# A change to a kernel

A Trainium2 kernel in raw Bass. Each change is traced through the code before it is run; then its result is given, and at the end why.

## The inputs

From the reference program:

~~~python
D_MODEL = 1024
BATCH = 1
SEQ = 512
DEPTH = 1
MLA_HEADS = 8
MLA_NOPE = 64
MLA_ROPE = 32
MLA_V = 64
MLA_Q_LORA = 512
MLA_KV_LORA = 256
DIL_HEADS = 8
DIL_HEAD_DIM = 64
DIL_PATTERNS = ((128, 1), (512, 4), (2048, 16))
DIL_WIDTH = DIL_HEADS * DIL_HEAD_DIM
MIX_WIDTH = MLA_HEADS * MLA_V + DIL_WIDTH
IN_COLS = MLA_Q_LORA + MLA_KV_LORA + MLA_ROPE + 3 * DIL_WIDTH
SPLITS = (MLA_Q_LORA,
          MLA_Q_LORA + MLA_KV_LORA,
          MLA_Q_LORA + MLA_KV_LORA + MLA_ROPE,
          MLA_Q_LORA + MLA_KV_LORA + MLA_ROPE + DIL_WIDTH,
          MLA_Q_LORA + MLA_KV_LORA + MLA_ROPE + 2 * DIL_WIDTH)
D_FF = 2816
CONV_WIDTH = 3
ROPE_THETA = 10000.0
EPS = 1e-6
Q_BLOCK = 128
NEG_INF = -1e30
DEPTH_2 = 2
MIX_WIDTH_2 = D_MODEL
DA_WIDTH = MIX_WIDTH_2 // 2
SC_WIDTH = MIX_WIDTH_2 // 4
LRU_WIDTH = MIX_WIDTH_2 - DA_WIDTH - SC_WIDTH
DA_HEAD_DIM = 64
DA_HEADS = DA_WIDTH // (2 * DA_HEAD_DIM)
NUM_BUCKETS = 32
MAX_DISTANCE = 128
SUBLN_EPS = 1e-5
SC_KERNEL = 3
def setup_inputs(seed=0):
    out = dict(first_inputs(seed))
    for name, value in second_inputs(seed + 1).items():
        if name != "x":
            out[name + "_2"] = value
    return out
def setup_inputs(seed=0):
    import zlib
    import numpy as np
    out = dict(_drawn_inputs(seed))
    spreads = {}
    factors = {'g_mix_norm': 5.883,
     'g_q_lat': 8.0,
     'g_kv_lat': 3.434,
     'g_mla_q_nope': 8.0,
     'g_mla_q_pe': 8.0,
     'g_mla_k_nope': 8.0,
     'g_mla_k_pe': 8.0,
     'g_dil_q': 8.0,
     'g_dil_k': 8.0,
     'b_conv': 4.054,
     'ffn1_norm_2': 4.244,
     'lam_k1_2': 5.199,
     'lam_k2_2': 8.0,
     'subln_gain_2': 20.081,
     'lru_conv_b_2': 113.392,
     'lru_ba_2': 200.0,
     'lru_bx_2': 200.0,
     'ffn2_norm_2': 6.284,
     'final_norm_2': 20.871,
     'lru_wa_2': 28.008,
     'lru_lambda_2': 25.312,
     'lru_conv_w_2': 8.0,
     'lru_wx_2': 8.0}
    for name, (base, spread) in spreads.items():
        noise = np.random.default_rng([zlib.crc32(name.encode()), seed]).standard_normal(out[name].shape)
        drawn = base * np.exp(spread * noise) if base else spread * noise
        out[name] = __import__('jax').numpy.asarray(drawn.astype(out[name].dtype))
    for name, factor in factors.items():
        out[name] = (out[name] * factor).astype(out[name].dtype)
    return out
~~~

## The kernel

This version passes the check below. Parts that the changes do not touch are left out, as marked.

~~~python
from contextlib import ExitStack
import math
import numpy as np
import concourse.bass as bass
from concourse import mybir
from concourse.alu_op_type import AluOpType as ALU
ACT = mybir.ActivationFunctionType
F32 = mybir.dt.float32
F32R = mybir.dt.float32r
I32 = mybir.dt.int32
P = 128
S = 512
# ... lines 13 to 70 left out
    at, n = {}, 0
# ... lines 72 to 74 left out
        at[name] = n
# ... lines 76 to 78 left out
    at, n = {}, 0
# ... lines 80 to 82 left out
        at[name] = n
        n += w
    return at, n
COL, NCOL = column_plan()
LCOL, NLCOL = layer_plan()
CONST = {name: n * P for n, name in enumerate(("ident", "ones", "perm64", "permq"))}
QAT = {3: (0, 0, 0), 2: (1, 0, 512), 0: (1, 384, 896), 1: (2, 0, 1024)}
KAT = {0: (0, 0, 0), 1: (1, 0, 512), 3: (1, 384, 896), 2: (2, 0, 1024)}
Q_ORDER = (3, 2, 0, 1)
# ... lines 92 to 94 left out
MAP_ROWS = {(0, 0): ((3, 1), slice(1, 4, 2)), (0, 1): ((3,), slice(3, 4)), (1, 0): ((2, 0), slice(0, 3, 2)), (1, 1): ((1, 2, 0), slice(0, 3))}
PACKED = 1280
# ... lines 97 to 107 left out
    def inc(self, kind, *step, by=1):
        if kind not in self.sems:
            self.sems[kind] = self.ctx.enter_context(self.nc.semaphore("s_" + kind))
        self.count[kind] = self.count.get(kind, 0) + by
        if self.built:
            assert self.value[step] == (kind, self.count[kind]), (kind, step)
        else:
            assert step not in self.value, step
            self.value[step] = (kind, self.count[kind])
        return self.sems[kind], by
    def land(self, kind, *step):
        return self.inc(kind, *step, by=16)
    def at(self, *step):
        if not self.built:
            return None, 0
        kind, v = self.value[step]
        return self.sems[kind], v
# ... lines 125 to 129 left out
def build(nc, wstream, ada_in, x_in, pos_in, cols_in, layer_in, const_in, strip_in, bucket_in, rel_in, lru_in, y_out):
    scratch = nc.dram_tensor("bias_by_distance", (8, 640), F32, kind="Internal").ap()
    strips_dram = nc.dram_tensor("bias_strips", (8, P, S), F32, kind="Internal").ap()
    with ExitStack() as ctx:
        sig = Signals(nc, ctx)
        inc, land, at = sig.inc, sig.land, sig.at
# ... lines 136 to 151 left out
        def region(name, tile, shape, dt=F32):
            return place(name, shape, dt, big + int(tile * TILE))
# ... lines 154 to 161 left out
        sel = place("sel", [P, 250])
# ... lines 163 to 168 left out
        stat = [place(f"stat{s}", [P, 16]) for s in range(4)]
        ps = ctx.enter_context(nc.psum_tensor("ps", [P, 8, S], F32))
        early = region("early", 0, [P, ADA_EARLY, UB, P])
        c32 = region("c32", 33.25, [P, DT, 32])
        part = [region(f"part{i}", 42 + 0.5 * i, [P, 2 * P]) for i in range(4)]
        lat_hi, lat_lo = region("lat_hi", 0, [P, 4, S], F32R), region("lat_lo", 4, [P, 4, S], F32R)
        zq, zk = region("zq", 0, [P, 4, S]), region("zk", 4, [P, 4, S])
        kpe = region("kpe", 8, [P, S])
        qn, qp, kn = region("qn", 17, [P, 4, S]), region("qp", 21, [P, 2, S]), region("kn", 4, [P, 4, S])
        qt, kt_ = region("qt", 9, [P, 8, S]), region("kt", 17, [P, 8, S])
        mla_out = [(region(f"mla_hi{i}", 9 + 2 * i, [P, S], F32R), region(f"mla_lo{i}", 10 + 2 * i, [P, S], F32R)) for i in range(4)]
        vt, zv = region("vt", 25, [P, 4, S]), region("zv", 17, [P, 4, S])
        sin_dil, cos_dq, cos_dk = (region(name, 29 + n, [P, S]) for n, name in enumerate(("sin_dil", "cos_dq", "cos_dk")))
        strip_row = region("strip_row", 32, [P, S])
        kv_hi, kv_lo = region("kv_hi", 33, [P, 2, S], F32R), region("kv_lo", 35, [P, 2, S], F32R)
        angles = [region("angle_dil", 34, [P, S]), region("angle_mla", 35, [P, S])]
        pos_i, rel = region("pos_i", 36, [1, S], I32), region("rel", 33, [32, 8])
        sin_mla, cos_q, cos_k = (region(name, 37 + n, [P, S]) for n, name in enumerate(("sin_mla", "cos_q", "cos_k")))
        onehot, dist = region("onehot", 38, [32, 2 * 640]), region("dist", 25, [8, 640])
        E = [region(f"E{s}", 33 + 2.5 * s, [P, PACKED]) for s in range(2)]
# ... lines 189 to 194 stand in the diff
        otok1, newton = region("otok1", 8, [P, S]), region("newton", 23, [17, S])
        turn_by = {"q": region("turn_q", 41, [P, P]), "k": region("turn_k", 41.25, [P, P])}
        up_hi, up_lo = region("up_hi", 33, [P, UB, P], F32R), region("up_lo", 37, [P, UB, P], F32R)
        def hi_of(u):
            return up_hi if u == N_UP else whi[u % 2]
        def lo_of(u):
            return up_lo if u == N_UP else wlo[u % 2]
        def by_heads(w):
            return w[:].rearrange("p b n -> p (b n)").rearrange("p (k e n) -> p k e n", k=2, e=2)
        def of_heads(w):
            return w[:].rearrange("p b n -> p (b n)").rearrange("p (k h e d) -> p k h e d", k=2, h=8, e=2)
        SEL_Z, SEL_P, SEL_PE, SEL_LQ, SEL_LKV, ROW_R, ROW_ONE = 0, 34, 55, 72, 89, 217, 233
        TURN_GAIN = own[:, 4:6]
        KV_EPS, Q_EPS = own[0:10, 1:2], own[0:17, 2:3]
        def acc(a):
            return (sq if a >= 20 else tmp[2:4])[BY_DVE.index(a) % 2]
        def stat_pair(p, e):
            return stat[2 * (1 - p % 2) + e]
        def row_r(p):
            return sel[:, ROW_R + 8 * (p % 2):ROW_R + 8 * (p % 2) + 8]
        def by_tile(w):
            return w[:, 0:12, :].rearrange("p (k t) n -> p k (t n)", k=4)
        def of_queries(w, lo, n):
            return w[:].rearrange("p (k h) n -> p k h n", k=4)[:, :, :, lo:lo + n]
        QUERY_PARTS = ((0, 256, 0, 64), (256, 384, 64, 32))
        z2 = region("z2", 0, [P, FT, S])
        EE = [[region(f"EE{h}{m}", 22 + 5 * h + 2.5 * m, [P, PACKED]) for m in range(2)] for h in range(2)]
        PT2 = region("PTT", 32, [P, PACKED])
        vtok2 = region("vtok2", 34.5, [P, 4, P])
        strip2 = [[region(f"strip{h}{m}", 35.5 + 2 * h + m, [P, S]) for m in range(2)] for h in range(2)]
        otok = tmp[0]
        W = [region(f"W{n}", 39.5 + n, [P, S]) for n in range(4)] + [tmp[3]]
        def C(name, w=P):
            return const[:, CONST[name]:CONST[name] + w]
# ... lines 229 to 232 left out
        def bank(b, m=P, n=S, lo=0):
            return ps[lo:lo + m, b, 0:n]
# ... lines 235 to 242 left out
        def ffn_gain(f, j):
            if f == "c":
                return col("ffn1_0", j)
            return lcol(int(f[1]), "mix" if f[0] == "1" else "next", j)
# ... lines 247 to 251 left out
        def tiny(h, n):
            at_ = 28 * (h % 2) + 4 * n
            return sel[:, at_:at_ + 4]
# ... lines 255 to 258 left out
        KEYS = [("kn", j) for j in range(4)]
# ... lines 260 to 263 left out
        SUMS_AFTER = {("qn", 1): 8, ("qn", 2): 9, ("kn", 2): 10}
# ... lines 265 to 270 left out
        def source(t):
# ... lines 272 to 276 left out
            if kind in ("qn", "kn"):
                return (qn if kind == "qn" else kn)[:, n, :], P, None, None, None
            return (zq if n < 4 else zk)[:, n % 4, :], P, None, cos_dq if n < 4 else cos_dk, sin_dil
        def pe_program(pe):
# ... lines 281 to 296 left out
            def total(b, key):
                pe.matmul(bank(b), C("ones"), rstd[:], start=True, stop=True).then_inc(*inc("total", "total", key))
            def total_last(key, last):
                pe.wait_ge(*at("added", key, DT - 2))
                pe.wait_ge(*at(last, 3))
                pe.matmul(bank(6), C("ones"), rstd[:], start=True, stop=False)
                pe.wait_ge(*at("x_sq", key, DT - 1))
                pe.matmul(bank(6), C("ones"), sq[1][:], start=False, stop=True).then_inc(*inc("total", "total", key))
            def ada_rows(a):
# ... lines 306 to 309 left out
                for kt in range(DT):
                    g = 32 * (kt % 4)
                    ins = pe.matmul(ps[g:g + 32, ROW_BANK[k % 2], 0:2 * P], c32[:, kt, :], early[:, a, 2 * kt:2 * kt + 2, :].rearrange("p b n -> p (b n)"),
# ... lines 313 to 339 left out
            pe.matmul(bank(1), C("ones")[0:1, :], tmp[1][0:1, :], start=True, stop=True).then_inc(*inc("pos", "pos"))
# ... lines 341 to 379 left out
            pe.matmul(ps[0:8, 1, 0:128], rel[:], onehot[:, 512:640], start=True, stop=True).then_inc(*inc("dist_mm", "dist_mm"))
# ... lines 381 to 388 left out
            pe.wait_ge(*at("sel"))
# ... lines 390 to 428 left out
            def statistics(t):
                n = NORMED.index(t)
                pe.wait_ge(*at("tile", t))
                if t == "pe":
                    ins = pe.matmul(bank(3), sel[0:96, SEL_PE:SEL_PE + P], sq[n % 2][0:96, :], start=False, stop=False)
                elif t[0] == "qn":
                    w = SEL_Z + 16 - 2 * t[1]
                    ins = pe.matmul(bank(3), sel[:, w:w + P], sq[n % 2][:], start=False, stop=False)
                elif t[0] == "qp":
                    w = SEL_P + 4 - 4 * t[1]
                    ins = pe.matmul(bank(3), sel[:, w:w + P], sq[n % 2][:], start=False, stop=(t[1] == 1))
                elif t[0] == "kn":
                    w = SEL_Z + 16 - 2 * t[1]
                    ins = pe.matmul(bank(2), sel[:, w:w + P], sq[n % 2][:], start=False, stop=(t[1] == 3))
                else:
                    w = SEL_Z + 16 - 2 * t[1]
                    pe.wait_ge(*at("sin", ("qp", 0)))
                    ins = pe.matmul(bank(7), sel[:, w:w + P], sq[n % 2][:], start=(t[1] == 0), stop=(t[1] == 7))
                ins.then_inc(*inc("stat", "stat", t))
            def turn(t):
# ... lines 449 to 454 left out
                elif t[0] == "qp":
# ... lines 456 to 458 left out
            def scale(t, b, *free):
                for step in free:
# ... lines 461 to 464 left out
                elif t == "pe":
                    pe.wait_ge(*at("r", "q"))
                    ins = pe.matmul(bank(b, 96), rows_4[:, 192:288], r_of["q"][:], start=True, stop=True)
                elif t[0] == "qn":
                    ins = pe.matmul(bank(b), rows[:, P * t[1]:P * t[1] + P], r_of["q"][:], start=True, stop=True)
                elif t[0] == "qp":
                    ins = pe.matmul(bank(b), rows_4[:, P * t[1]:P * t[1] + P], r_of["q"][:], start=True, stop=True)
                elif t[0] == "kn":
# ... lines 473 to 478 left out
            def head_scores(h, *free):
                for step in free:
                    pe.wait_ge(*at(*step))
                pe.wait_ge(*at("head", ("kn", h // 2)))
                pe.wait_ge(*at("k_pe"))
                if h > 0:
                    pe.wait_ge(*at("top", h - 1))
                for i in Q_ORDER:
                    b, off, _ = QAT[i]
                    ins = pe.matmul(ps[:, b, off:off + P * (i + 1)], qt[0:96, h, P * i:P * (i + 1)], kt_[0:96, h, 0:P * (i + 1)], start=True, stop=True)
                ins.then_inc(*inc("scores", "scores", h))
            def pair_scores(p, step):
                if step == 0:
                    pe.wait_ge(*at("head", ("z", p - 4)))
                    pe.wait_ge(*at("head", ("z", p)))
# ... lines 494 to 496 left out
                for e, i in MAP_STEP[step]:
                    b, off = MAP_AT[e, i]
                    lo, w = 64 * e, P * (i + 1)
                    ins = pe.matmul(ps[:, b, off:off + w], zq[lo:lo + 64, p - 4, P * i:w], zk[lo:lo + 64, p - 4, 0:w], start=True, stop=True)
                ins.then_inc(*inc("scores", "pair_scores", p, step))
            def head_values(h):
                pe.wait_ge(*(at("values_ok", h // 2) if h < 8 else at("tile", ("z", 8 + (h - 8) // 2))))
                if h:
                    pe.wait_ge(*at("turned", h - 1, 1))
                src = vt[:, h // 2, :] if h < 8 else zv[:, (h - 8) // 2, :]
                for j in range(4):
                    ins = pe.transpose(ps[:, 4, P * j:P * (j + 1)], src[:, P * j:P * (j + 1)], C("ident"))
# ... lines 509 to 515 stand in the diff
                    elif b == 1 and h % 2 == 0:
                        pe.wait_ge(*at("vtok", h))
                    else:
                        pe.wait_ge(*(at("turned", h - 1, 2 - b) if h else at("head", ("kn", 2))))
                    for j in range(4):
                        if KAT[j][0] == b:
                            for i in range(j, 4):
# ... lines 523 to 557 stand in the diff
                    pe.wait_ge(*at("lo", u))
                for step in free:
                    pe.wait_ge(*at(*step))
                for kt in range(4 * half, 4 * half + 4):
                    ins = mm3(bank(b), u % 2, kt * 2 + m, P, ahi[:, kt, :], alo[:, kt, :], kt == 0, kt == DT - 1)
                if half:
                    ins.then_inc(*(inc("unit", "unit", u) if m else inc("tile_mm", "z_mm", j)))
            product("pe")
# ... lines 566 to 568 left out
            for n, t in enumerate(PROJECTED):
# ... lines 570 to 582 left out
                if t == ("v", 2):
                    scale(("qn", 1), 0, ("head", "pe"))
                    scale(("qn", 2), 1, ("head", ("qn", 0)))
            z_half(0, 0, 6, ("sin", ("qp", 1)))
            scale(("qn", 3), 0, ("head", ("qn", 1)))
            scale(("qp", 0), 1, ("head", ("qn", 2)))
            z_half(0, 1, 6)
            scale(("qp", 1), 0, ("head", ("qn", 3)))
            statistics(("z", 0))
            scale("rms", 1, ("head", ("qp", 0)))
            scale(("kn", 0), 3)
            z_half(1, 0, 6, ("moved", ("z", 0)))
            scale(("kn", 1), 5, ("tile", ("v", 2)))
            z_half(1, 1, 6)
            scale(("kn", 2), 3, ("head", ("kn", 0)))
            scale(("kn", 3), 5, ("head", ("kn", 1)))
            head_scores(0, ("values_ok", 3), ("head", ("qp", 1)))
            statistics(("z", 1))
# ... lines 601 to 608 stand in the diff
                z_half(h + 2, 1, 6)
                if h:
                    head_turn(h, (2,))
                else:
                    head_turn(h, (0, 1))
                if h < 7:
                    head_scores(h + 1)
                if h == 0:
                    head_turn(h, (2,))
                if h < 6:
                    statistics(("z", h + 2))
                elif h == 6:
# ... lines 621 to 634 stand in the diff
            pair_scores(4, 1)
            z_half(11, 1, 6)
            scale(("z", 5), 7, ("head", ("z", 1)))
            def wo_part(c, kts):
                u = N_WO + c // 4
                if kts[0] == 0:
                    pe.wait_ge(*at("lo", u))
                    pe.wait_ge(*(at("x_part", c - 1) if c else at("tile", ("z", 11))))
                    pe.wait_ge(*at("out_lo", 3))
# ... lines 644 to 647 left out
            def wo_rest(c, kts, *free):
                u = N_WO + 2 + c // 4
                pe.wait_ge(*at("lo", u))
                for step in free:
# ... lines 652 to 656 left out
            for p in range(4, 8):
# ... lines 658 to 661 left out
                if p < 6:
                    scale(("z", p - 2), 7, ("head", ("z", p + 1)))
# ... lines 664 to 669 left out
                else:
                    wo_rest(0, (0, 1, 2), ("pair_top", 7, 1), ("out_lo", 6))
                wo_part(c + 1, (0, 1))
                head_turn(2 * p + 1, (0, 1))
                if p < 6:
                    scale(("z", p + 2), 7, ("head", ("z", p - 2)))
                wo_part(c + 1, (2, 3))
                head_turn(2 * p + 1, (2,))
                pair_mix(p)
# ... lines 679 to 685 left out
            for c in range(4):
                wo_rest(c, (3,), ("out_lo", 7))
            for c in range(4, 8):
                wo_rest(c, range(4), {4: ("turned", HEADS - 1, 2), 5: ("turned", HEADS - 1, 1), 6: ("out_lo", 7), 7: ("head", ("z", 7))}[c])
# ... lines 690 to 734 left out
            def layer(l):
# ... lines 736 to 760 left out
                def scores(h, step):
# ... lines 762 to 771 left out
                    ins.then_inc(*inc("scores", "scores2", l, h, step))
# ... lines 773 to 779 left out
                def turn(h, banks, *free):
                    for step in free:
                        pe.wait_ge(*at(*step))
                    for b in banks:
                        pe.wait_ge(*(at("turned2", l, h, 0) if b == 2 else at("prob2", l, h)))
                        for j in range(4):
                            if KAT[j][0] == b:
                                for i in range(j, 4):
                                    src, to = QAT[i][2] + P * j, KAT[j][1] + P * (i - j)
                                    ins = pe.transpose(ps[:, (3, 4, 3)[b], to:to + P], EE[h % 2][0][:, src:src + P], C("ident"))
                        ins.then_inc(*inc("turn", "turn2", l, h, b))
                def mix(h):
# ... lines 792 to 794 left out
                    for i in range(4):
                        if i < 3:
                            pe.wait_ge(*at("turned2", l, h, i))
                        for j in range(i + 1):
                            src = KAT[j][2] + P * (i - j)
                            ins = pe.matmul(ps[:, 5, P * i:P * (i + 1)], PT2[:, src:src + P], vtok2[:, j, :], start=(j == 0), stop=(j == i))
                    ins.then_inc(*inc("mix", "mix2", l, h))
                def features(h):
                    pe.wait_ge(*at("otok", l, h))
                    for i in range(4):
                        ins = pe.transpose(ps[:, 5, P * i:P * (i + 1)], otok[:, P * i:P * (i + 1)], C("ident"))
                    ins.then_inc(*inc("features", "features", l, h))
# ... lines 807 to 914 left out
        def act_program(act):
            def split(u):
                act.wait_ge(*at("raw", AT[UNITS[u]]))
                if u == N_UP:
                    act.wait_ge(*at("pair_mix", 7))
                elif u >= 2:
                    act.wait_ge(*at("unit", u - 2))
                act.activation(hi_of(u)[:], raw[AT[UNITS[u]] % 2][:], ACT.Copy).then_inc(*inc("hi", "hi", u))
# ... lines 923 to 929 left out
            def residual(name, gain, sum_key, banks_done, j0=0):
                for m in range(2 if gain else 0):
                    j = j0 + m
                    act.wait_ge(*at(name, j))
                    if gain:
                        if j == 0 and banks_done:
                            act.wait_ge(*at(*banks_done))
                        act.activation(ahi[:, j, :], x[:, j, :], ACT.Copy, scale=gain(j)).then_inc(*inc("a_hi", "a_hi", sum_key, j))
# ... lines 938 to 970 left out
            def ada_copy(a):
                k = EARLY.index(a)
                act.wait_ge(*at("ada_rows", a))
                act.activation(part[k % 4][:], ps[:, ROW_BANK[k % 2], 0:2 * P], ACT.Copy).then_inc(*inc("ada_copy", "ada_copy", a))
# ... lines 975 to 1026 left out
            def latent(kind, j, b, hi, gain, u=None):
                if u is not None:
                    act.wait_ge(*at("unit", u))
                act.activation(hi[:, j, :], bank(b), ACT.Copy, scale=col(gain, j)).then_inc(*inc("lat_hi", "lat_hi", kind, j))
# ... lines 1031 to 1045 left out
            def split_queries(g):
# ... lines 1047 to 1049 left out
                for n, (a, b, lo, w) in enumerate(QUERY_PARTS):
                    act.activation(by_tile(whi[u % 2])[:, :, a:b].rearrange("p k (h d) -> p k h d", h=4),
                                   of_queries(raw[AT["qb", g] % 2], lo, w), ACT.Copy).then_inc(*inc("hi", *(("hi", u) if n else ("hi_q", u))))
# ... lines 1053 to 1056 left out
            def squares(t, rows, b):
                n = NORMED.index(t)
                if n >= 2:
                    act.wait_ge(*at("stat", NORMED[n - 2]))
# ... lines 1061 to 1063 left out
            def projected(t):
                b = projected_bank(t)
                act.wait_ge(*(at("unit", UNIT_ENDS[t]) if t in UNIT_ENDS else at("tile_mm", t)))
                if t[0] == "v":
                    act.activation(vt[:, t[1], :], bank(b), ACT.Copy).then_inc(*inc("tile", "tile", t))
                else:
                    tile, rows, _, _, _ = source(t)
                    act.activation(tile, bank(b, rows), ACT.Copy)
                    squares(t, rows, b)
            def z_out(j, b):
                u = UNIT["z", 6 + j - j % 2]
                act.wait_ge(*(at("unit", u) if j % 2 else at("z_mm", j)))
                if j < 8:
                    act.activation((zq if j < 4 else zk)[:, j % 4, :], bank(b), ACT.Copy)
# ... lines 1078 to 1082 left out
                    for r in range(4):
                        w, to = slice(32 * r, 32 * r + 32), 32 * (r ^ 1)
                        ins = act.activation(tmp[n % 2][to:to + 32, :], ps[w, b, :], ACT.Copy, scale=TURN_GAIN[w, j // 4:j // 4 + 1])
                    ins.then_inc(*inc("moved", "moved", ("z", j)))
                else:
                    act.activation(zv[:, j - 8, :], bank(b), ACT.Copy).then_inc(*inc("tile", "tile", ("z", j)))
            def head_seed(kind, b, n, bias):
                out = seed_of[kind]
                act.wait_ge(*at("r_clear", kind))
                act.wait_ge(*at("stat", {"q": ("qp", 1), "kv": ("kn", 3), "z": ("z", 7)}[kind]))
                act.activation(out[0:n, :], ps[0:n, b, :], ACT.Ln, bias=bias).then_inc(*inc("head_seed", "head_log", kind))
                act.wait_ge(*at("head_log", kind))
                act.activation(out[0:n, :], out[0:n, :], ACT.Exp, scale=-0.5).then_inc(*inc("head_seed", "head_seed", kind))
            def split_kv():
                act.wait_ge(*at("raw", AT["kvb", 0]))
                act.wait_ge(*at("unit", N_KVB - 2))
                for kt in range(2):
                    for e in range(2):
                        act.activation(by_heads(whi[N_KVB % 2])[:, kt, e, :].rearrange("p (h d) -> p h d", h=8),
                                       of_heads(raw[AT["kvb", 0] % 2])[:, kt, :, e, :], ACT.Copy).then_inc(*inc("hi", *(("hi", N_KVB) if kt and e else ("hi_kv", kt, e))))
            for t in PROJECTED:
# ... lines 1104 to 1108 left out
                if t == ("kn", 0):
                    act.wait_ge(*at("own"))
                    head_seed("q", 3, 17, Q_EPS)
                if t == ("kn", 1):
# ... lines 1113 to 1116 left out
            z_out(1, 6)
            def head_exp(h):
                act.wait_ge(*at("top", h))
                st, e = stat[h % 2], E[h % 2]
                for i in Q_ORDER:
                    w = slice(QAT[i][2], QAT[i][2] + P * (i + 1))
                    ins = act.activation(e[:, w], e[:, w], ACT.Exp, bias=st[:, 4 + i:5 + i], accum_out=st[:, 8 + i:9 + i])
                ins.then_inc(*inc("exp", "exp", h))
# ... lines 1125 to 1143 stand in the diff
                    st, maps = stat_pair(p, e), E_pair[p][e]
                    for i in MAP_ROWS[step, e][0]:
                        w = slice(QAT[i][2], QAT[i][2] + P * (i + 1))
# ... lines 1147 to 1153 stand in the diff
            for h in range(8):
                if h % 2 == 0 and h:
                    pair_out(h // 2 - 1)
                if h % 2:
                    split(9 + h // 2)
                if h == 0:
                    z_out(h + 2, 6)
                head_turned(h)
# ... lines 1162 to 1166 left out
                elif h < 7:
# ... lines 1168 to 1201 left out
            def convolved(f, i, m, off):
# ... lines 1203 to 1208 left out
                elif off == 0:
# ... lines 1210 to 1212 left out
            def feed_forward(f, sum_key, gain, root_key=None):
                for i in range(HALF):
# ... lines 1215 to 1230 left out
                    for m in range(2):
                        act.wait_ge(*at("product" if f == "c" else "up_out", f, i, m))
                        act.activation(hhi[:, 2 * i + m, :], tmp[m][:], ACT.Copy).then_inc(*inc("h_hi", "h_hi", f, 2 * i + m))
# ... lines 1234 to 1240 left out
            def layer(l):
# ... lines 1242 to 1247 left out
                def exp(h, step):
                    act.wait_ge(*at("top2", l, h, step))
                    for m in range(2):
                        st, e = stat[2 * (h % 2) + m], EE[h % 2][m]
# ... lines 1252 to 1254 left out
                    ins.then_inc(*inc("exp", "exp2", l, h, step))
                def values(h):
# ... lines 1257 to 1259 left out
                    act.activation(vtok2[:], ps[:, 4, :].rearrange("p (j d) -> p j d", j=4), ACT.Copy).then_inc(*inc("vtok", "vtok2", l, h))
                def turned(h):
                    if h > 0:
                        act.wait_ge(*at("mix2", l, h - 1))
                    for b, w, to in ((0, 512, 0), (1, 512, 512), (2, 256, 1024)):
                        act.wait_ge(*at("turn2", l, h, b))
                        act.activation(PT2[:, to:to + w], ps[:, (3, 4, 3)[b], 0:w], ACT.Copy).then_inc(*inc("turned", "turned2", l, h, b))
# ... lines 1267 to 1278 left out
                def head_out(h):
                    act.wait_ge(*at("features", l, h))
                    act.activation(mixed_parts(h)[0], bank(5), ACT.Copy, scale=lsmall[l][:, 6:7]).then_inc(*inc("mixed_hi", "mixed_hi", l, h))
                def split_mixed(n):
                    act.wait_ge(*at("mixed", l, n))
                    act.activation(mixed_parts(n)[0], z2[:, MIXED_AT[n], :], ACT.Copy).then_inc(*inc("mixed_hi", "mixed_hi", l, n))
# ... lines 1285 to 1306 left out
                def conv_in(f):
                    act.wait_ge(*at("conv_p", l, f))
                    act.activation(z2[:, 16 + f, :], z2[:, 18 + f, :], ACT.Copy, scale=lcol(l, "sc_w", 4 + f)).then_inc(*inc("sc_1", "sc_1", l, f))
# ... lines 1310 to 1380 left out
        def dve_program(dve):
# ... lines 1382 to 1583 left out
            for l in range(LAYERS):
# ... lines 1585 to 1592 left out
                dve.reciprocal(a[:, 14:16], a[:, 14:16]).then_inc(*inc("decay", "decay_r", l))
# ... lines 1594 to 1621 left out
            def head_root(kind, b, n, bias):
                y, t, r = seed_of[kind][0:n, :], newton[0:n, :], r_of[kind]
                dve.wait_ge(*at("head_seed", kind))
                dve.wait_ge(*at("stat", {"q": ("qp", 1), "kv": ("kn", 3), "z": ("z", 7)}[kind]))
# ... lines 1626 to 1633 left out
            def head(t, b):
                dve.wait_ge(*at("scale", t))
                tile, rows, _, _, _ = source(t)
                if t[0] in ("qn", "kn"):
                    if t[0] == "kn":
                        dve.wait_ge(*at("head", ("qp", 1)))
                    out, n = (qt, 0) if t[0] == "qn" else (kt_, 2)
                    for e in range(2):
                        w = slice(64 * e, 64 * e + 64)
                        ins = dve.scalar_tensor_tensor(out[0:64, 2 * t[1] + e, :], tile[w], gains[w, n:n + 1], ps[w, b, :], ALU.mult, ALU.mult)
                elif t[0] == "qp":
                    dve.wait_ge(*at("roped", t))
                    for i in range(4):
                        w = slice(32 * i, 32 * i + 32)
                        ins = dve.tensor_tensor(qt[64:96, 4 * t[1] + i, :], tile[w], ps[w, b, :], ALU.mult)
# ... lines 1649 to 1651 left out
                ins.then_inc(*inc("head", "head", t))
# ... lines 1653 to 1670 left out
            head("pe", 0)
            head(("qn", 0), 1)
            head(("qn", 1), 0)
            head_root("kv", 2, 10, KV_EPS)
            head(("qn", 2), 1)
            head(("qn", 3), 0)
            head(("qp", 0), 1)
            head(("qp", 1), 0)
# ... lines 1679 to 1683 left out
            head(("kn", 0), 3)
            split(8)
            head(("kn", 1), 5)
            head(("kn", 2), 3)
            head(("kn", 3), 5)
            def head_top(h):
                dve.wait_ge(*at("scores", h))
# ... lines 1691 to 1694 left out
                st = stat[h % 2]
                for i in Q_ORDER:
                    b, off, to = QAT[i]
                    w = P * (i + 1)
                    dve.tensor_tensor_reduce(out=E[h % 2][:, to:to + w], in0=ps[:, b, off:off + w], in1=strip_row[:, S - w:S],
                                             scale=96.0 ** -0.5, scalar=-3e38, op0=ALU.add, op1=ALU.max,
                                             accum_out=st[:, i:i + 1]).then_inc(*inc("row_max", "row_max", h, i))
                dve.wait_ge(*at("row_max", h, Q_ORDER[-1]))
                dve.tensor_scalar(st[:, 4:8], st[:, 0:4], -1.0, None, ALU.mult).then_inc(*inc("top", "top", h))
            def pair_top(p, step):
# ... lines 1705 to 1707 left out
                elif step == 0:
                    dve.wait_ge(*at("turn", 2 * p - 3, 2))
                for e in range(2):
                    st, maps = stat_pair(p, e), E_pair[p][e]
                    for i in MAP_ROWS[step, e][0]:
                        b, off = MAP_AT[e, i]
                        w, to = P * (i + 1), QAT[i][2]
                        ins = dve.tensor_tensor_reduce(out=maps[:, to:to + w], in0=ps[:, b, off:off + w], in1=strip_row[:, S - w:S],
                                                       scale=64.0 ** -0.5, scalar=-3e38, op0=ALU.add, op1=ALU.max, accum_out=st[:, i:i + 1])
                    ins.then_inc(*inc("row_max", "row_max_p", p, step, e))
                for e in range(2):
                    st, at_ = stat_pair(p, e), MAP_ROWS[step, e][1]
                    dve.wait_ge(*at("row_max_p", p, step, e))
                    ins = dve.tensor_scalar(st[:, 4:8][:, at_], st[:, 0:4][:, at_], -1.0, None, ALU.mult)
                ins.then_inc(*inc("top", "pair_top", p, step))
            def pair_norm(p):
                for e in range(2):
                    st, maps = stat_pair(p, e), E_pair[p][e]
                    dve.wait_ge(*at("pair_exp", p, 1, e))
                    dve.reciprocal(st[:, 12:16], st[:, 8:12]).then_inc(*inc("row_r", "row_r", 2 * p + e))
                    dve.wait_ge(*at("row_r", 2 * p + e))
                    for i in Q_ORDER:
# ... lines 1730 to 1755 stand in the diff
                if h == 6:
                    head_root("z", 7, 16, EPS[0:16])
# ... lines 1758 to 1772 stand in the diff
            head(("z", 1), 7)
            split(13)
            pair_top(4, 1)
            head(("z", 5), 7)
            pair_norm(4)
            def x_wo(c):
                j, u = c % 8, N_WO + c // 4
# ... lines 1780 to 1786 left out
            for p in range(4, 8):
# ... lines 1788 to 1794 left out
                if p < 6:
                    head(("z", p - 2), 7)
# ... lines 1797 to 1801 left out
                if p < 6:
                    head(("z", p + 2), 7)
# ... lines 1804 to 1888 left out
            def layer(l):
# ... lines 1890 to 1898 left out
                def top(h, step):
# ... lines 1900 to 1903 left out
                    for m in range(2):
                        if step == 0:
                            dve.wait_ge(*at("strip2", l, h, m))
                        st, e = stat[2 * slot + m], EE[slot][m]
                        for i in MAP_ROWS[step, m][0]:
                            b, off = MAP_AT[m, i]
                            w, to = P * (i + 1), QAT[i][2]
# ... lines 1911 to 1913 left out
                    for m in range(2):
                        st, at_ = stat[2 * slot + m], MAP_ROWS[step, m][1]
# ... lines 1916 to 1918 left out
                def prob(h):
# ... lines 1920 to 1923 left out
                    dve.reciprocal(st1[:, 12:16], st1[:, 8:12]).then_inc(*inc("row_sum_r", "row_sum_r2", l, h))
# ... lines 1925 to 1938 left out
                def sub_scale(h):
# ... lines 1940 to 1948 left out
                    if h > 0:
                        dve.wait_ge(*at("features", l, h - 1))
                    dve.tensor_tensor(otok[:].rearrange("p (i d) -> p i d", i=4), ps[:, 5, :].rearrange("p (i d) -> p i d", i=4),
                                      tiny(h, SCALE).unsqueeze(2).broadcast_to([P, 4, P]), ALU.mult).then_inc(*inc("otok", "otok", l, h))
# ... lines 1953 to 2095 left out
        def pool_program(pool):
# ... lines 2097 to 2101 left out
            pool.memset(sel[:], 0.0).then_inc(*inc("constants", "sel_clear"))
# ... lines 2103 to 2107 left out
            pool.memset(sel[0:64, SEL_Z + 16:SEL_Z + 17], 1.0 / 64).then_inc(*inc("constants", "sel_low"))
            pool.wait_ge(*at("sel_low"))
            for i in range(4):
                pool.memset(sel[32 * i:32 * i + 32, SEL_P + 12 + i:SEL_P + 13 + i], 1.0 / 32).then_inc(*inc("constants", "sel_p", i))
                pool.wait_ge(*at("sel_p", i))
            pool.memset(sel[64:P, SEL_Z + 17:SEL_Z + 18], 1.0 / 64)
            pool.memset(sel[64:96, SEL_PE + 16:SEL_PE + 17], 1.0 / 32).then_inc(*inc("constants", "sel"))
            pool.wait_ge(*at("sel"))
            pool.wait_ge(*at("const"))
            pool.tensor_tensor(own[0:10, 3:4], C("ident")[0:10, 8:9], C("ident")[0:10, 9:10], ALU.add).then_inc(*inc("constants", "own_a"))
            pool.wait_ge(*at("own_a"))
            pool.tensor_tensor(sel[:, ROW_ONE:ROW_ONE + 17], C("ident")[:, 0:17], C("ident")[:, 32:49], ALU.add).then_inc(*inc("constants", "row_one"))
            pool.tensor_scalar(KV_EPS, own[0:10, 3:4], 1e-6 - 1e-12, 1e-12, ALU.mult, ALU.add)
            pool.tensor_scalar(Q_EPS, C("ident")[0:17, 16:17], 1e-6 - 1e-12, 1e-12, ALU.mult, ALU.add).then_inc(*inc("constants", "own"))
# ... lines 2122 to 2136 left out
            for r in range(4):
                w, at_ = slice(32 * r, 32 * r + 32), COL["g_dq"]
# ... lines 2139 to 2151 left out
            pool.wait_ge(*at("head", ("qp", 1)))
            pool.dma_start(kt_[64:96, :, :], kpe[64:96, :].unsqueeze(1).broadcast_to([32, 8, S])).then_inc(*land("d_kpe", "k_pe"))
            for j in range(8):
                if j == 5:
                    pool.wait_ge(*at("scores", 5))
# ... lines 2157 to 2228 left out
        for program, engine in programs:
# ... lines 2230 to 2293 left out
def constants():
    ident = np.eye(P)
# ... lines 2296 to 2378 left out
~~~

## The check

Each version is built for the chip and then run in the instruction-level simulator with its race detector on. The run must end, and the outputs must be finite and agree with the reference within bounds. A version can fail by a data race, a semaphore race, a deadlock, NaN or inf, wrong values, a read of memory that it has not written, or a refusal by the build. The simulator fills memory that was never written with NaN and refuses most reads of bytes that still belong to an earlier tile. The race detector takes semaphore waits and drains, with what follows from them, as order. Queue order serves between TensorE's matmuls and transposes, except in the row-tile case below; on another engine it does not order a compute instruction's write after an earlier compute instruction's read, whatever the distance. It also counts as data races, when nothing orders them, two engines on one PSUM bank and 32-partition quadrant, reads included; two matmuls from different row tiles of one tiling mode into one bank and quadrant; and two Pool instructions in which different Q7 cores both read or both write the same 16 partitions, the cores being counted from each operand's start partition. A wait on an engine's compute instruction covers its earlier compute instructions. Most reads of SBUF or PSUM bytes last written under another tensor's name are refused, padding included.

## Change 1, to the kernel above

~~~diff
--- before.py
+++ after.py
@@ -189,6 +189,11 @@
         PT, vtok = region("PT", 38, [P, PACKED]), region("vtok", 40.5, [P, 4, P])
         E_pair = {p: E if p % 2 else [region(f"EX{p}{e}", 24 + 2.5 * e, [P, PACKED]) for e in range(2)] for p in range(4, 8)}
         PT_pair = (PT, region("PT_odd", 29, [P, PACKED]))
+        PT_low, PT_high, PT_rest = region("PT_low", 17, [P, 1024]), region("PT_high", 22, [P, 1024]), region("PT_rest", 43.5, [P, 256])
+        def turned_map(h, at_, w):
+            if h % 2 and h < 8:
+                return PT_rest[:, at_ - 1024:at_ - 1024 + w] if at_ >= 1024 else (PT_high if h == 7 else PT_low)[:, at_:at_ + w]
+            return PT_pair[h % 2][:, at_:at_ + w]
         seed_of = {"q": region("seed_q", 40, [17, S]), "kv": rstd, "z": region("seed_z", 21, [16, S])}
         r_of = {"q": region("r_q", 40, [P, S], F32R), "kv": place("r_kv", [P, S], F32R, at_rstd), "z": region("r_z", 21, [P, S], F32R)}
         rows, rows_4 = region("rows", 41.5, [P, 16 * 64], F32R), region("rows_4", 24, [P, 9 * 32], F32R)
@@ -509,7 +514,7 @@
                 ins.then_inc(*inc("values", "values", h))
             def head_turn(h, banks):
                 maps = E[h % 2] if h < 8 else E_pair[h // 2][h % 2]
-                pe.wait_ge(*(at("exp", h) if h < 8 else at("norm", h)))
+                pe.wait_ge(*at("norm", h))
                 for b in banks:
                     if b == 2:
                         pe.wait_ge(*at("turned", h, 0))
@@ -523,35 +528,15 @@
                                 src, to = QAT[i][2] + P * j, KAT[j][1] + P * (i - j)
                                 ins = pe.transpose(ps[:, (3, 4, 3)[b], to:to + P], maps[:, src:src + P], C("ident"))
                     ins.then_inc(*inc("turn", "turn", h, b))
-            def head_mix(h, *free):
-                e = h % 2
-                for step in free:
-                    pe.wait_ge(*at(*step))
-                pe.wait_ge(*at("vtok", h - e))
-                if e == 0 and h:
-                    pe.wait_ge(*at("out_lo", h // 2 - 1))
-                for i in range(4):
-                    if i < 3:
-                        pe.wait_ge(*at("turned", h, i))
-                    lo = P * i + 64 * e
-                    for j in range(i + 1):
-                        src = KAT[j][2] + P * (i - j)
-                        ins = pe.matmul(ps[:, 5, lo:lo + 64], PT[:, src:src + P], vtok[:, j, 64 * e:64 * e + 64], start=(j == 0), stop=(j == i))
-                ins.then_inc(*inc("mix", "mix", h))
             def pair_mix(p):
                 pe.wait_ge(*at("vtok", 2 * p))
-                pe.wait_ge(*at("out_lo", p - 1))
+                pe.wait_ge(*(at("out_lo", p - 1) if p else at("head", ("kn", 3))))
                 for j, b in ((0, 0), (1, 1), (3, 1), (2, 2)):
                     pe.wait_ge(*at("turned", 2 * p + 1, b))
                     src, w = KAT[j][2], S - P * j
                     for e in range(2):
-                        ins = pe.matmul(ps[64 * e:64 * e + 64, 5, P * j:S], vtok[:, j, 64 * e:64 * e + 64], PT_pair[e][:, src:src + w], start=(j == 0), stop=(j == 2))
+                        ins = pe.matmul(ps[64 * e:64 * e + 64, 5, P * j:S], vtok[:, j, 64 * e:64 * e + 64], turned_map(2 * p + e, src, w), start=(j == 0), stop=(j == 2))
                 ins.then_inc(*inc("mix", "pair_mix", p))
-            def pair_features(p):
-                pe.wait_ge(*at("otok", p))
-                for i in range(4):
-                    ins = pe.transpose(ps[:, 5, P * i:P * (i + 1)], otok1[:, P * i:P * (i + 1)], C("ident"))
-                ins.then_inc(*inc("features", "pair_features", p))
             def z_half(j, half, b, *free):
                 u, m = UNIT["z", 6 + j - j % 2 if j < 8 else 6 + j - j % 2], j % 2
                 if half == 0:
@@ -601,8 +586,6 @@
             head_values(0)
             for h in range(8):
                 z_half(h + 2, 0, 6, ("moved", ("z", h + 1)) if h < 7 else ("tile", ("z", 8)))
-                if h % 2 == 0 and h:
-                    pair_features(h // 2 - 1)
                 if h:
                     pe.wait_ge(*at("mod", 10 + h))
                     head_turn(h, (0, 1))
@@ -621,14 +604,14 @@
                     scale(("z", 0), 7)
                 else:
                     scale(("z", 4), 7, ("head", ("z", 0)))
-                head_mix(h, *([("head", ("kn", 3))] if h == 0 else []))
+                if h % 2:
+                    pair_mix(h // 2)
                 ada_sums(11 + h, 3, 0)
                 if h % 2 and h < 7:
                     head_values(h + 1)
             z_half(10, 0, 6, ("tile", ("z", 9)))
             pair_scores(4, 0)
             z_half(10, 1, 6)
-            pair_features(3)
             scale(("z", 1), 7, ("head", ("z", 4)))
             head_values(8)
             z_half(11, 0, 6, ("tile", ("z", 10)))
@@ -1125,19 +1108,21 @@
             def head_values(h):
                 act.wait_ge(*at("values", h))
                 if h:
-                    act.wait_ge(*(at("mix", h - 1) if h <= 8 else at("pair_mix", h // 2 - 1)))
+                    act.wait_ge(*at("pair_mix", h // 2 - 1))
                 act.activation(vtok[:], ps[:, 4, :].rearrange("p (j d) -> p j d", j=4), ACT.Copy).then_inc(*inc("vtok", "vtok", h))
             def head_turned(h):
-                if h == 9:
+                if h >= 2 and h != 9:
+                    act.wait_ge(*at("pair_mix", h // 2 - 1))
+                if h == 1:
+                    act.wait_ge(*at("scores", 1))
+                elif h == 7:
+                    act.wait_ge(*at("scores", 6))
+                    act.wait_ge(*at("r", "z"))
+                elif h == 9:
                     act.wait_ge(*at("roped", ("z", 7)))
-                elif h >= 10:
-                    act.wait_ge(*at("pair_mix", h // 2 - 1))
-                elif h >= 1:
-                    act.wait_ge(*at("mix", h - 1))
-                out = PT if h < 8 else PT_pair[h % 2]
                 for b, w, to in ((0, 512, 0), (1, 512, 512), (2, 256, 1024)):
                     act.wait_ge(*at("turn", h, b))
-                    act.activation(out[:, to:to + w], ps[:, (3, 4, 3)[b], 0:w], ACT.Copy).then_inc(*inc("turned", "turned", h, b))
+                    act.activation(turned_map(h, to, w), ps[:, (3, 4, 3)[b], 0:w], ACT.Copy).then_inc(*inc("turned", "turned", h, b))
             def pair_exp(p, step):
                 act.wait_ge(*at("pair_top", p, step))
                 for e in range(2):
@@ -1147,7 +1132,7 @@
                         ins = act.activation(maps[:, w], maps[:, w], ACT.Exp, bias=st[:, 4 + i:5 + i], accum_out=st[:, 8 + i:9 + i])
                     ins.then_inc(*inc("exp", "pair_exp", p, step, e))
             def pair_out(p):
-                act.wait_ge(*(at("pair_features", p) if p < 4 else at("pair_mix", p)))
+                act.wait_ge(*at("pair_mix", p))
                 act.activation(mla_out[p][0][:] if p < 4 else ahi[:, p, :], bank(5), ACT.Copy).then_inc(*inc("out_hi", "out_hi", p))
             head_values(0)
             head_exp(0)
@@ -1730,26 +1715,26 @@
                         w = slice(QAT[i][2], QAT[i][2] + P * (i + 1))
                         ins = dve.tensor_scalar(maps[:, w], maps[:, w], st[:, 12 + i:13 + i], None, ALU.mult)
                     ins.then_inc(*inc("norm", "norm", 2 * p + e))
-            def head_sum(h):
+            def head_norm(h):
+                st, maps = stat[h % 2], E[h % 2]
                 dve.wait_ge(*at("exp", h))
-                if h >= 4:
-                    dve.wait_ge(*at("otok", h // 2 - 2))
-                dve.reciprocal(row_r(h // 2).rearrange("p (i e) -> p e i", e=2)[:, h % 2, :], stat[h % 2][:, 8:12]).then_inc(*inc("row_r", "row_r", h))
-            def pair_otok(p):
-                dve.wait_ge(*at("mix", 2 * p + 1))
-                dve.wait_ge(*at("row_r", 2 * p + 1))
-                dve.wait_ge(*(at("pair_features", p - 1) if p else at("k_pe")))
-                dve.tensor_tensor(otok1[:].rearrange("p (g d) -> p g d", d=64), ps[:, 5, :].rearrange("p (g d) -> p g d", d=64),
-                                  row_r(p).unsqueeze(2).broadcast_to([P, 8, 64]), ALU.mult).then_inc(*inc("otok", "otok", p))
+                dve.reciprocal(st[:, 12:16], st[:, 8:12]).then_inc(*inc("row_r", "row_r", h))
+                dve.wait_ge(*at("row_r", h))
+                for i in Q_ORDER:
+                    w = slice(QAT[i][2], QAT[i][2] + P * (i + 1))
+                    ins = dve.tensor_scalar(maps[:, w], maps[:, w], st[:, 12 + i:13 + i], None, ALU.mult)
+                ins.then_inc(*inc("norm", "norm", h))
             def pair_out(p):
                 hi, lo = mla_out[p] if p < 4 else (ahi[:, p, :], alo[:, p, :])
                 dve.wait_ge(*at("out_hi", p))
                 dve.tensor_tensor(lo[:] if p < 4 else lo, bank(5), (hi[:] if p < 4 else hi).bitcast(F32), ALU.subtract).then_inc(*inc("out_lo", "out_lo", p))
             head_top(0)
             sine(("z", 1))
+            head_norm(0)
             ada_acc(11)
             for h in range(8):
                 if h:
+                    head_norm(h)
                     ada_out(10 + h, 3, 0)
                 if h % 2 == 0 and h:
                     pair_out(h // 2 - 1)
@@ -1758,15 +1743,12 @@
                 ada_acc(12 + h)
                 if h % 2:
                     split(9 + h // 2)
-                head_sum(h)
                 if h < 7:
                     head_top(h + 1)
                 if h < 6:
                     sine(("z", h + 2))
                 else:
                     head(("z", 4 * (h - 6)), 7)
-                if h % 2:
-                    pair_otok(h // 2)
             ada_out(18, 3, 0)
             pair_top(4, 0)
             pair_out(3)
~~~

### Trace

1. The diff in order.
 - Regions: adds `PT_low` (tiles 17 to 19), `PT_high` (22 to 24), `PT_rest` (43.5 to 44) and `turned_map`.
 - `head_turn`: always waits `norm`.
 - TensorE functions: `head_mix` and `pair_features` go. `pair_mix` serves p 0 to 7 on bank 5, with `("head", ("kn", 3))` for p = 0.
 - TensorE loop: `pair_features` calls go, and `head_mix(h, ...)` on every h becomes `pair_mix(h // 2)` on odd h only.
 - ScalarE: `head_values`, `head_turned` and `pair_out` wait on `pair_mix`. The destination is `turned_map`.
 - VectorE: `head_sum` and `pair_otok` go. `head_norm` scales E in place with `stat[:, 12:16]`.

2. Do the `turned_map` indices hold? The KAT sources are j=0 at 0, width 512; j=1 at 512, width 384; j=3 at 896, width 128; j=2 at 1024, width 256. For odd h < 8 the first three stay below 1024, and the last becomes `PT_rest[:, 0:256]`. `head_turned` writes 0:512, 512:1024 and 1024:1280 through the same function, so writer and reader agree in name and bytes.

3. Is the new arithmetic right? E rows are queries, and `head_norm` multiplies row block i by `st[:, 12+i]`, the reciprocal of the Exp sum. After the transposes, keys are on partitions. `vtok[:, j, 64e:64e+64]` as stationary gives features 64e to 64e+63 by queries, the layout that the removed `pair_features` produced. Both operands are F32 and the width is at most 512. `start` at j = 0 covers all columns of its two quadrants. The two heads use different column tiles and the same full row tile, so `start` of one head does not clear the other.

4. Does `stat[h % 2][:, 12:16]` race on VectorE between h and h+2? `head_norm(h)` waits `exp(h)`, which ScalarE issued after `top(h)`, and that signal covers the earlier VectorE readers of norm h-2. Exp writes columns 8:12 and `head_norm` reads them after its wait. `head_turn` waits for the last of the in-place scalings. These are ordered.

5. Is `PT_low` free? It covers `kt_` heads 0 and 1. `head_turned(1)` waits `scores 1`, which covers scores 0. At h = 3 the write waits `pair_mix(0)`, and at h = 5 `pair_mix(1)`. `zv[:, 0]` on tile 17 is written by `z_out(8)` in ScalarE trip 6, after the TensorE signal for z 8, which follows `pair_mix(2)`. No overlap is left open.

6. Is `PT_high` free at h = 7? It covers `kt_` heads 5 and 6 and `newton` on 23. The waits are `scores 6` and `("r", "z")`. The printed lines show no other user at that time. `PT_rest` lies on `part3`, an early adaLN buffer, and starts where `rows` ends (41.5 + 2 = 43.5). The last reads of `part3` are in lines left out.

7. Is there a cycle of waits? PE trip 0 waits `norm 0`, which needs `exp 0` and `top 0`, both from `scores 0` before the loop. For h = 2, ScalarE `pair_out(0)` waits `pair_mix(0)`, at the end of PE trip 1. That needs `turned(1, b)`, which needs `turn(1, b)` and `scores 1`, both earlier on TensorE. `out_lo(0)` comes in VectorE trip 2 and is needed by `pair_mix(1)` in trip 3. `r z` is already needed by `scale(("z", 0), 7)` in trip 6. No cycle appears.

8. Bank 5: `pair_mix(0)` waits for `head kn 3`, the last reader from `scale(("kn", 3), 5)`. Later ones wait `out_lo(p-1)`, which follows `out_hi(p-1)`. Both readers are covered.

9. Which waits went away with `head_mix` on even h? It held `pe.wait_ge(*at("turned", h, i))` for i = 0, 1, 2. Index 2 guards bank 3: `head_turn(h, (2,))` transposes into `ps[:, (3, 4, 3)[2], ...]`, which is bank 3, and ScalarE empties it with `activation(turned_map(h, 1024, 256), ps[:, 3, 0:256])`, signalling `turned(h, 2)`. Straight after the mix, TensorE runs `ada_sums(11 + h, 3, 0)`, whose bank argument is 3.

10. Trip h = 0 by hand on TensorE: `head_turn(0, (0, 1))`, `head_scores(1)` (waits `top 0`), `head_turn(0, (2,))` (waits `turned(0, 0)`), `statistics(("z", 2))` (waits `tile z2`), no `pair_mix`, then `ada_sums(11, 3, 0)`. Does any of these waits cover `turned(0, 2)`? `turned(0, 0)` comes before it. `top 0` is a VectorE signal from before the loop. `tile z2` follows ScalarE `z_out(2, 6)`, issued before `head_turned(0)`. None does.

11. Could `ada_sums` be ordered by its own input? Its body is left out. Its operand comes from `ada_acc(11 + h)`, which VectorE issues before the loop for 11 and in trip h-1 otherwise, ahead of the turn of head h, so that signal cannot imply `turned(h, 2)`. Bank 3's earlier reader `ada_out(10 + h)` is covered by `mod 10 + h`, which is also before `head_turn(h)`. Its arguments carry no head step. An unseen wait that covers `turned(h, 2)` could still order it.

12. A middle trip, h = 4: `head_turn(4, (2,))` waits `turned(4, 0)`, `head_scores(5)` waits `top 4`, `statistics(("z", 6))` waits `tile z6`, then `ada_sums(15, 3, 0)`. The gap is the same. At h = 6, `scale(("z", 0), 7)` waits on the z root, again not on head 6's copy. On odd h, `pair_mix` waits `turned(h, 2)` before `ada_sums`, so those trips are safe.

13. What follows? The adaLN matmul writes bank 3 while ScalarE may still be reading or waiting to read the transposed block there. The PSUM page of the Trainium skill says that two engines on one bank and quadrant at once is a collision, that the hardware does not arbitrate it, and that semaphores must guard by bank. TensorE's own order says nothing about the ScalarE read.

14. Weighing: the indices, arithmetic, regions and wait cycles closed as far as printed. The left-out lines could still hold waits on removed steps, but nothing printed shows one. The fault met first, in trip 0, is the unordered pair `activation(..., ps[:, 3, 0:256])` for `turned(0, 2)` against `ada_sums(11, 3, 0)`. The forecast is a data race on PSUM bank 3.

Verdict before the run: it fails with a data race (chance of passing: 14 in 100).

### Result

The version failed with a data race.

~~~text
PsumBankConflict: PSUM bank conflict (core 0): Activation READ(ps) and the earlier PE WRITE(ps) both use PSUM bank 3, partitions 0-31, and nothing orders them: the earlier instruction is PE instruction #516 and engine Activation is only synchronized with PE instructions through #513.
Prior Instruction I-3768 :  PE Matmult out=[dt.float32@ps_set+1537:[[4096, 128], [1, 1]]] in=[dt.float32@const_60_set+128:[[512, 128], [1, 1]], dt.float32@tmp3_79_set+128:[[512, 128], [1, 128]]] start_tensor_calc=True stop_tensor_calc=True tile_size=(128, 128) tile_position=(0, 0)  update:S[s_ada_mm]++1
Current Instruction I-938 : ACT Activation wait:S[s_turn]>=3 out=[dt.float32@PT_128_set+1024:[[1280, 128], [1, 256]]] in=[dt.float32@ps_set+1536:[[4096, 128], [1, 256]], 0, 1, 0] func=ActivationFunctionType.Copy  update:S[s_turned]++1
~~~

## Trying a fix

Steps 9 to 14 found this fault. The current instruction, waiting `s_turn` at 3, reads `ps_set+1536` into `PT` column 1024: head 0's third copy. The prior PE matmul #516, signalling `s_ada_mm`, writes `ps_set+1537`, also bank 3. Even trips need `turned(h, 2)` before `ada_sums`.

~~~diff
--- before.py
+++ after.py
@@ -607,4 +607,6 @@
                 if h % 2:
                     pair_mix(h // 2)
+                else:
+                    pe.wait_ge(*at("turned", h, 2))
                 ada_sums(11 + h, 3, 0)
                 if h % 2 and h < 7:
~~~

The wait puts ScalarE's last bank 3 read before `ada_sums` in trips 0, 2, 4 and 6; odd trips already wait in `pair_mix`. The awaited copy needs `turn(h, 2)` and earlier mixes, all issued before, so no cycle shows. Bank 4 keeps its `turned` and `vtok` waits. The risk is a hidden second fault: the new regions over `kt_`, `newton` and `part3`, or an unprinted line that leaned on a removed wait. Chance of passing: 77 in 100.

The patched version passed the check.

The pass confirms that the wait for `turned(h, 2)` orders bank 3 in trip 0, and it bears out the forecast that no cycle or second fault showed; the patched version was not run on a chip. The patch cures the fault. Whether trips 2, 4 and 6 needed it rests on left-out lines, and no run tested them alone.

## Why change 1 failed

The deciding rule, two engines on one bank and quadrant with nothing ordering them, is in the check's text and on the PSUM page of the Trainium skill. Before the change, `head_mix` ran on every head and waited for `turned(h, i)` with i = 0, 1, 2 ahead of `ada_sums`. The hardware does not arbitrate, so a chip is exposed too: a collision, or an overwritten column of the turned map (not run).

The trace in hindsight. Steps 9 and 10 decided it: the wait lost on even heads and the walk of trip 0.

Step 12 overreached with "The gap is the same" for h = 4. Only h = 0 is printed with `z_out(h + 2, 6)` ahead of `head_turned(h)`. For later heads the call is in left-out lines, and if it follows `head_turned`, `tile z6` could cover `turned(4, 2)`. The same holds for "again not on head 6's copy": the z root needs ScalarE's `head_seed` for z, whose call is left out, and if that call follows `head_turned(6)`, the root covers `turned(6, 2)`. The failing run shows trip 0 only.

Steps 6 and 11 also leaned on left-out lines. The failing run closes step 11's doubt for trip 0: no unseen wait orders the pair. Its reason is wrong for h = 0, though: VectorE signals `norm 0` in `head_norm(0)` before it issues `ada_acc(11)`, so nothing printed holds that issue ahead of the turn of head 0. The patched version keeps the new regions and the bank 5 waits, and its pass supports steps 5 to 8 in the simulator.

To carry over. When a consumer moves from every head to every second head, list the waits it carried and check, for the heads left out, what still orders each later write after the last read of the same bytes, and in PSUM each access by another engine after the copy out of the same bank and quadrant.
